# A change to a kernel

A Trainium2 kernel in raw Bass. Each change is traced through the code before it is run; then its result is given, and at the end why.

## The inputs

From the reference program:

~~~python
D_MODEL = 2048
BATCH = 1
SEQ = 256
DEPTH = 1
CHUNK = 64
D_MIX = D_MODEL
D_LRU = D_MIX // 2
N_LRU_HEADS = 8
LRU_HEAD_DIM = D_LRU // N_LRU_HEADS
D_SC = D_MIX - D_LRU
N_SC_GROUPS = 16
SC_GROUP_DIM = D_SC // N_SC_GROUPS
LRU_CONV_W = 4
SC_CONV_W = 3
RG_C = 8.0
D_FF = 5632
EPS = 1e-6
D_IN = 2 * D_LRU + 3 * D_SC
kernel_name = "hybrid_rglru_shortconv_macaron_block"
_drawn_inputs = setup_inputs
def setup_inputs(seed: int = 0) -> dict:
    key = jax.random.key(seed)
    ks = jax.random.split(key, 32)
    f32 = jnp.float32
    def nrm(k, shape, fan_in):
        return jax.random.normal(k, shape, f32) * (fan_in ** -0.5)
    def gain(k, shape):
        return 1.0 + 0.05 * jax.random.normal(k, shape, f32)
    L = DEPTH
    u = jax.random.uniform(ks[20], (L, D_LRU), f32, 0.9, 0.999)
    a0 = u ** (1.0 / RG_C)
    lam = jnp.log(a0) - jnp.log1p(-a0)
    return {
        "x": jax.random.normal(ks[0], (BATCH, SEQ, D_MODEL), f32),
        "ffn1_pre_g": gain(ks[1], (L, D_MODEL)),
        "ffn1_w_gate": nrm(ks[2], (L, D_MODEL, D_FF), D_MODEL),
        "ffn1_w_up": nrm(ks[3], (L, D_MODEL, D_FF), D_MODEL),
        "ffn1_w_down": nrm(ks[4], (L, D_FF, D_MODEL), D_FF),
        "ffn1_post_g": gain(ks[5], (L, D_MODEL)),
        "mix_pre_g": gain(ks[6], (L, D_MODEL)),
        "w_in": nrm(ks[7], (L, D_MODEL, D_IN), D_MODEL),
        "lru_conv_w": nrm(ks[8], (L, LRU_CONV_W, D_LRU), LRU_CONV_W),
        "lru_conv_b": 0.01 * jax.random.normal(ks[9], (L, D_LRU), f32),
        "lru_w_r": nrm(ks[10], (L, N_LRU_HEADS, LRU_HEAD_DIM, LRU_HEAD_DIM), LRU_HEAD_DIM),
        "lru_b_r": 0.01 * jax.random.normal(ks[11], (L, N_LRU_HEADS, LRU_HEAD_DIM), f32),
        "lru_w_i": nrm(ks[12], (L, N_LRU_HEADS, LRU_HEAD_DIM, LRU_HEAD_DIM), LRU_HEAD_DIM),
        "lru_b_i": 0.01 * jax.random.normal(ks[13], (L, N_LRU_HEADS, LRU_HEAD_DIM), f32),
        "lru_lambda": lam,
        "sc_conv_w": nrm(ks[14], (L, SC_CONV_W, D_SC), SC_CONV_W),
        "w_out": nrm(ks[15], (L, D_MIX, D_MODEL), D_MIX),
        "mix_post_g": gain(ks[16], (L, D_MODEL)),
        "ffn2_pre_g": gain(ks[17], (L, D_MODEL)),
        "ffn2_w_gate": nrm(ks[18], (L, D_MODEL, D_FF), D_MODEL),
        "ffn2_w_up": nrm(ks[19], (L, D_MODEL, D_FF), D_MODEL),
        "ffn2_w_down": nrm(ks[21], (L, D_FF, D_MODEL), D_FF),
        "ffn2_post_g": gain(ks[22], (L, D_MODEL)),
    }
def setup_inputs(seed=0):
    import zlib
    import numpy as np
    out = dict(_drawn_inputs(seed))
    spreads = {}
    factors = {'lru_conv_b': 3.309, 'lru_b_r': 64.0, 'lru_b_i': 52.549, 'ffn2_post_g': 3.577}
    for name, (base, spread) in spreads.items():
        noise = np.random.default_rng([zlib.crc32(name.encode()), seed]).standard_normal(out[name].shape)
        drawn = base * np.exp(spread * noise) if base else spread * noise
        out[name] = __import__('jax').numpy.asarray(drawn.astype(out[name].dtype))
    for name, factor in factors.items():
        out[name] = (out[name] * factor).astype(out[name].dtype)
    return out
~~~

## The kernel

This version passes the check below. Parts that the changes do not touch are left out, as marked.

~~~python
import concourse.bass as bass
from concourse import mybir
from contextlib import ExitStack
import math
P = 128
TOK = 2
W = 512
GK = 2
SLOTS = 4
EPS = 1e-6
def hybrid_block_kernel(nc, x, f1_pre, f1_wg, f1_wu, f1_wd, f1_post, mix_pre, w_in, conv_w, conv_b,
                        w_r, b_r, w_i, b_i, lam, sc_w, w_out, mix_post, f2_pre, f2_wg, f2_wu, f2_wd,
# ... lines 13 to 37 left out
    before, uses, last_use, count = [], [], [None] * SLOTS, [0] * SLOTS
# ... lines 39 to 108 left out
    with ctx:
# ... lines 110 to 218 left out
        def bank(n, width=W, start=0):
# ... lines 220 to 278 left out
        unit_hi, unit_lo = sem("unit_hi"), sem("unit_lo")
        unit_used = sem("unit_used")
        sums_done = sem("sums_done")
        t_hi_done, t_lo_done = sem("t_hi_done"), sem("t_lo_done")
        bank_done = sem("bank_done")
        m1_out = sem("m1_out")
        evac = sem("evac")
        act_ready = sem("act_ready")
        pair_hid = sem("pair_hid")
        hT_out = sem("hT_out")
        x32_done = sem("x32_done")
        form_sum, form_hi, form_lo = sem("form_sum"), sem("form_hi"), sem("form_lo")
        resid_kept, resid_back = sem("resid_kept"), sem("resid_back")
        d_full = [sem(f"d_full{n}") for n in range(4)]
        d_hi_done, d_lo_done, d_used = sem("d_hi_done"), sem("d_lo_done"), sem("d_used")
        d_sums = sem("d_sums")
        d_b12 = [sem(f"d_b12_{n}") for n in range(2)]
        d_pair = [sem(f"d_pair{n}") for n in range(2)]
        d_u1 = sem("d_u1")
        dsum_hi_done, dsum_lo_done = sem("dsum_hi_done"), sem("dsum_lo_done")
        d_form, d_form_hi, d_form_lo = sem("d_form"), sem("d_form_hi"), sem("d_form_lo")
        n1_done, n1_out = sem("n1_done"), sem("n1_out")
        n6_done, n7_done = sem("n6_done"), sem("n7_done")
        rest_ready = sem("rest_ready")
        rest_added = sem("rest_added")
        kept_out = sem("kept_out")
        pair_done = sem("pair_done")
        def seven(q, p):
            return p in SEVEN[q[1]]
        def d_loaded(f, p):
            loads = [32 if g in DS else 16 for g in range(p % 4, NU, 4)]
            return f * sum(loads) + sum(loads[:p // 4 + 1])
        def pair_sem(f, g):
            return (ds_count(f, g) - 1) % 2
        def d_pair_sum(f, g):
            n = (ND - NF_D) * f + DS.index(g)
            return d_pair[n % 2], 16 * (n // 2 + 1)
        def u1_by_dve(f, g):
            return g >= GF and g in DS
        def u1_count(f, g):
            return NF_D * f + DS.index(g) - (ND - NF_D) + 1
        def d_pairs(f, g):
            return 16 * ((ds_count(f, g) - 1) // 2 + 1)
        def d_count(f, p):
            return NU * f + p + 1
        def ds_count(f, p):
            return ND * f + DS.index(p) + 1
        def unit_count(f, q, p):
            return lin(q, GP, UNITS * f + p + 1)
        def turns(q, a, b):
            it, c = q
            return b if isinstance(it, int) else it * a + b
        def seven_place(q, p):
            return first_seven[q[1]] + SEVEN[q[1]].index(p)
        def seven_count(f, q, p):
            return turns(q, turn_sevens, NS * f + seven_place(q, p) + 1)
        def sums_count(f, q, p, back=0):
            return turns(q, 2 * turn_sevens, 2 * (NS * f + seven_place(q, p) + 1) - back)
        def seven_sem(q, p):
            return seven_place(q, p) % 2
        def pair_count(f, q, p):
            units = [p in SEVEN[c] for c in range(HALVES)]
            return turns(q, 16 * sum(units[1:1 + TURN]), 16 * (sum(units) * f + sum(units[:q[1] + 1])))
        def raw_loads(c, p):
            return [32 if r in SEVEN[c] else 16 for r in range(p % 4, p + 1, 4)]
        def raw_count(f, q, p):
            halves = [sum(raw_loads(c, p % 4 + 4)) for c in range(HALVES)]
            return turns(q, sum(halves[1:1 + TURN]),
                         sum(halves) * f + sum(halves[:q[1]]) + sum(raw_loads(q[1], p)))
        def two_back(f, q, p):
            n = seven_place(q, p) - 2
            c = max(c for c in range(HALVES) if first_seven[c] <= n)
            return unit_count(f, (q[0], c), SEVEN[c][n - first_seven[c]])
        BLOCKS = [(0, 0), (0, 1), (1, 0), (1, 1), (0, 2), (0, 3), (1, 2), (1, 3)]
        NBLK = len(BLOCKS)
        CONV_W, CONV_B, B_R, B_I, LAM, SC_W = (
            3 * KD + HEADS * n for n in (0, TAPS_A, TAPS_A + 1, TAPS_A + 2, TAPS_A + 3, TAPS_A + 4))
        HI_FIRST = ("split:0 hi:0 split:1 hi:1 split:2 split:3 hi:2 hi:3 split:4 hi:4 split:5 hi:5 "
                    "split:6 split:7 hi:6 hi:7")
        LO_FIRST = HI_FIRST.replace("hi", "lo")
        HI = ("square:0 split:0 hi:0 split:1 split:2 square:1 hi:1 split:3 hi:2 hi:3 split:4 hi:4 "
              "split:5 hi:5 split:6 split:7 hi:6 hi:7")
# ... lines 361 to 367 stand in the diff
        Z = [(kind, jc) for kinds in (("gate", "lru"), ("c", "x", "b")) for jc in range(JC) for kind in kinds]
        Z_COL = {kind: n * DL for n, kind in enumerate(("lru", "gate", "b", "c", "x"))}
        NZ = len(Z)
        Z_SCALE = {(q + 1, 3 if q else 5): q for q in range(NZ)}
        Z_TAKE = {(q + 2, 0): q for q in range(NZ - 1)}
        del Z_TAKE[8, 0]
        Z_TAKE[8, 3] = 6
        Z_TAKE[NZ, 5] = NZ - 1
        Y_PART = {(6, 6): 0, (8, 0): 1, (8, 5): 2, (NZ, 5): 3}
        block = ctx.enter_context(nc.Block())
        @block.sync
        def _(sync):
            def load(pl, j, src):
                s = pl.slot(j)
                if not pl.first(j):
                    sync.wait_ge(lo_ready, pl.freed(j))
                sync.dma_start(raw[:, s], src).then_inc(raw_full[s], 16)
            def load_gain(g, first=0, end=D):
                sync.dma_start(gpost[:, first:end], g[:, first:end].broadcast_to([P, end - first])).then_inc(gpost_in, 16)
            def load_small_b():
                row = 0
                for a, n in ((mix_pre[0].rearrange("(k p) -> k p", p=P), KD), (f2_pre[0].rearrange("(k p) -> k p", p=P), KD)):
                    sync.dma_start(small_b[row:row + n, :], a).then_inc(small_b_in, 16)
                    row += n
                for a, n in ((conv_w[0].rearrange("t (k p) -> (t k) p", p=P), TAPS_A),
                             (conv_b[0].rearrange("(k p) -> k p", p=P), 1), (b_r[0], 1), (b_i[0], 1),
                             (lam[0].rearrange("(k p) -> k p", p=P), 1),
                             (sc_w[0].rearrange("t (k p) -> (t k) p", p=P), TAPS_B)):
                    sync.dma_start(small_b[row:row + n * HEADS, :], a).then_inc(small_b_in, 16)
                    row += n * HEADS
            def load_chunk(pl, w, c, js):
                for j in js:
                    load(pl, j, w[:, GK * j:GK * j + GK, columns(c)])
            def ffn(f):
                up, down = starts[f"up{f + 1}"], starts[f"down{f + 1}"]
                w_gate, w_up, w_down = ffn_w[f]
                for j in range(GP):
                    load_chunk(Place(up), w_gate, 0, [j])
                    for k in (X_LOADS[j] if f == 0 else ()):
                        t, c = BLOCKS[k]
                        sync.dma_start(resid[:, t, columns(c)], x_v[:, t, columns(c)]).then_inc(x_in[k], 16)
                if f == 0:
                    load_small_b()
                for j in range(GP):
                    load_chunk(Place(up + GP), w_up, 0, [j])
                    if f == 1 and j == 3:
                        sync.wait_ge(resid_new, 2 * NBLK)
                        sync.dma_start(keep, resid[:]).then_inc(resid_kept, 16)
                load_half(f, w_gate, (0, 0))
                with sync.Fori(0, (HALVES - 2) // TURN) as it:
                    for c in range(1, 1 + TURN):
                        load_half(f, (w_gate, w_up)[c % 2], (it, c))
                load_half(f, w_up, (0, HALVES - 1))
                for g in range(NU):
                    if g < 4:
                        sync.wait_ge(unit_used, unit_count(f, (0, HALVES - 1), 4 + g))
                    else:
                        sync.wait_ge(d_used, d_count(f, g - 4))
                    if g == DS[ND - NF_D - 1] + 4:
                        load_gain((f1_post, f2_post)[f], 0, 2 * W)
                    first = 2 * W * (g // GF)
                    k, b = GK * KK[g], d_raw[d_place(g)]
                    if g in DS:
                        sync.dma_start(b[:, B12], w_down[:, k + 1, first + W:first + 2 * W]
                                       ).then_inc(d_b12[pair_sem(f, g)], 16)
                        sync.dma_start(b[:, B21:B22 + 1].rearrange("p n c -> p (n c)"),
                                       w_down[:, k, first:first + 2 * W]).then_inc(d_full[g % 4], 16)
                        sync.dma_start(b[:, B11], w_down[:, k + 1, first:first + W]).then_inc(d_full[g % 4], 16)
                    else:
                        sync.dma_start(b.rearrange("p (k n) c -> p k (n c)", k=GK),
                                       w_down[:, k:k + GK, first:first + 2 * W]).then_inc(d_full[g % 4], 16)
                pl = Place(down)
                for j in range(2 * SLOTS):
                    if j < SLOTS:
                        if j % 2 == 0:
                            sync.wait_ge(d_used, d_count(f, NU - 4 + j // 2))
                        sync.dma_start(raw[:, pl.slot(j)], w_down[:, GK * j:GK * j + GK, columns(2)]
                                       ).then_inc(raw_full[pl.slot(j)], 16)
                    else:
                        load(pl, j, w_down[:, GK * (j - SLOTS):GK * (j - SLOTS) + GK, columns(3)])
# ... lines 448 to 507 left out
        def _(pool):
# ... lines 509 to 514 left out
            def splits(r):
                pl = Place(starts[PHASE[r]])
                for j in POOL_SPLITS[r]:
# ... lines 518 to 577 left out
        def _(act):
# ... lines 579 to 583 left out
            def split(pl, j):
# ... lines 585 to 628 left out
            def hand_over(r):
                pl = Place(starts[PHASE[r]])
                act.wait_ge(cst_ready, min(r, 1) + 1)
                for what, n in order(HI_FIRST if r == 0 else HI):
                    if what == "split":
                        split(pl, n)
# ... lines 635 to 656 left out
            def first_chunks(f):
                pl = Place(starts[f"up{f + 1}"])
                for j in range(GP, 2 * GP):
# ... lines 660 to 664 left out
                    split(pl, j)
# ... lines 666 to 742 left out
            def summed_chunks(g0, n_groups, hook):
                with act.Fori(0, NC - 1) as it:
                    pl = Place(g0 + n_groups, it, n_groups)
                    for j in range(n_groups):
# ... lines 747 to 750 left out
                        split(pl, j)
            def ffn(f):
# ... lines 753 to 801 left out
                for j in range(SLOTS):
                    split(last, j)
                first_sum_out(f, 1)
                for j in range(SLOTS, 2 * SLOTS):
                    split(last, j)
# ... lines 807 to 903 left out
            for q in range(1, NZ):
                for j in range(GP):
                    mixer_steps(q, j)
                    split(Place(starts["in"] + GP * q), j)
            for j in range(GP):
                mixer_steps(NZ, j)
                split(Place(starts["out"]), j)
# ... lines 911 to 915 left out
        def _(dve):
# ... lines 917 to 922 left out
            def split(pl, j):
# ... lines 924 to 940 left out
            def update(d, n, t, c):
# ... lines 942 to 960 left out
            def hand_over(r):
                pl = Place(starts[PHASE[r]])
                for what, n in order((LO_FIRST, LO, LO)[r]):
                    if what == "split":
                        if n - 1 in POOL_SPLITS[r]:
                            dve.wait_ge(lo_ready, pl.count(n - 1))
                        split(pl, n)
                    elif what == "lo":
# ... lines 969 to 975 left out
                    else:
                        update(r - 1, n, *BLOCKS[n])
# ... lines 978 to 1021 left out
            def first_chunks(f):
                pl = Place(starts[f"up{f + 1}"])
                for j in range(GP, 2 * GP):
# ... lines 1025 to 1028 left out
                    split(pl, j)
# ... lines 1030 to 1120 left out
            def summed_chunks(d, g0, n_groups, hook):
                with dve.Fori(0, NC - 1) as it:
                    for j in range(n_groups):
# ... lines 1124 to 1126 left out
                        split(Place(g0 + n_groups, it, n_groups), j)
            def ffn(f):
# ... lines 1129 to 1190 left out
                for j in range(SLOTS):
                    split(last, j)
# ... lines 1193 to 1195 left out
                for j in range(SLOTS, 2 * SLOTS):
                    split(last, j)
# ... lines 1198 to 1399 left out
            for q in range(1, NZ):
                for j in range(GP):
                    mixer_steps(q, j)
                    split(Place(starts["in"] + GP * q), j)
            for j in range(GP):
                mixer_steps(NZ, j)
                split(Place(starts["out"]), j)
# ... lines 1407 to 1410 left out
            for t in range(TOK):
                gain_bank(2, NC - 1, t)
                post_norm(2, t)
                for c in range(NC):
                    update(2, NC * t + c, t, c)
        @block.tensor
        def _(pe):
            te = nc.tensor
            def products(pl, j, hi, lo, kt, t, dst, start, stop, onto=False):
                s = pl.slot(j)
                for k in range(GK):
                    xh, xl = hi[:, kt + k, part(t)], lo[:, kt + k, part(t)]
# ... lines 1423 to 1427 left out
            def group(pl, j, hi, lo, jk, n_groups, banks):
                pe.wait_ge(lo_ready, pl.count(j))
                for t in range(TOK):
                    last = products(pl, j, hi, lo, GK * jk, t, banks[t], jk == 0, jk == n_groups - 1)
                last.then_inc(w_used, 1)
            def last_groups(pl, j0, hi, lo, n_groups, banks, at_group=None, r=None):
                for t in range(TOK):
                    for j in range(j0, n_groups):
# ... lines 1436 to 1441 left out
                        last = products(pl, j, hi, lo, GK * j, t, banks[t], j == 0, j == n_groups - 1)
# ... lines 1443 to 1511 left out
            def three(dst, xs, hi, lo, start, stop):
                te.matmul(dst, xs[0], hi, start=start, stop=False)
                te.matmul(dst, xs[0], lo, start=False, stop=False)
# ... lines 1515 to 1766 left out
~~~

## The check

Each version is built for the chip and then run in the instruction-level simulator with its race detector on. The run must end, and the outputs must be finite and agree with the reference within bounds. A version can fail by a data race, a semaphore race, a deadlock, NaN or inf, wrong values, a read of memory that it has not written, or a refusal by the build. The simulator fills memory that was never written with NaN and refuses most reads of bytes that still belong to an earlier tile.

## Change 1, to the kernel above

~~~diff
--- before.py
+++ after.py
@@ -361,7 +361,7 @@
         LO = ("part:0 part:1 post:0 update:0 update:1 split:0 lo:0 split:1 post:1 split:2 update:2 lo:1 update:3 "
               "lo:2 update:4 lo:3 bank:0 update:5 split:4 lo:4 bank:1 update:6 lo:5 split:6 "
               "update:7 split:7 lo:6 lo:7")
-        POOL_SPLITS = ((), (3, 5), (3, 5))
+        POOL_SPLITS = ((), (), ())
         def order(steps):
             return [(what, int(n)) for what, n in (step.split(":") for step in steps.split())]
         PHASE = ("up1", "in", "up2")
~~~

### Trace

1. The diff has one hunk. `POOL_SPLITS` goes from `((), (3, 5), (3, 5))` to `((), (), ())`. It touches the GpSimd loop in `splits(r)`, the guarded wait in VectorE's `hand_over(r)`, the semaphore `lo_ready`, and weight groups 3 and 5 of phases `in` (r = 1) and `up2` (r = 2). `LO`, `HI`, `HI_FIRST` and `LO_FIRST` are unchanged. No shape, bank or allocation changes.

2. Who splits which group in each hand-over, before the change?
- r = 0: VectorE runs `LO_FIRST`, which holds split:0 to split:7, all eight. `POOL_SPLITS[0]` is empty, so this round is untouched.
- r = 1, 2: VectorE runs `LO`. Its split steps, read in order, are split:0, split:1, split:2, split:4, split:6, split:7. Groups 3 and 5 are missing.
- GpSimd runs `for j in POOL_SPLITS[r]:`, so j = 3 and 5: exactly the two groups missing from `LO`.
- ScalarE runs `HI`, with split:0 to split:7, its own half of each group.
The low half of groups 3 and 5 therefore belongs to GpSimd in rounds 1 and 2.

3. After the change the GpSimd loop runs zero trips for every r. Does VectorE take the two groups over? Its loop is `for what, n in order((LO_FIRST, LO, LO)[r])`, driven by the string alone, and `LO` still lacks split:3 and split:5. `POOL_SPLITS` enters VectorE's code only in `if n - 1 in POOL_SPLITS[r]`. So no engine performs the low split of groups 3 and 5 in phases `in` and `up2`.

4. Waits removed with the block. On VectorE, `dve.wait_ge(lo_ready, pl.count(n - 1))` was emitted for n = 4 and n = 6; both go. On GpSimd, whatever waits the loop body held go too. The bodies of both `split` functions and of the GpSimd loop are left out.

5. Does GpSimd's split increment `lo_ready`? In the passing code VectorE, before split:4, waits for `lo_ready >= pl.count(3)`, having itself split only 0, 1, 2. TensorE's `group` opens with `pe.wait_ge(lo_ready, pl.count(j))`, so `pl.count(j)` is the value that marks group j as split. VectorE blocks at that wait and cannot supply the increment for group 3; the test is keyed on `POOL_SPLITS`, which points to GpSimd as the supplier. Removing the loop removes two increments per round.

6. Is `pl.count` adjusted by `POOL_SPLITS`? The tables `before, uses, last_use, count` and `Place` are set up from line 38, and `POOL_SPLITS` is assigned near line 364, later and inside `with ctx`. The class body is left out. The printed wait on `pl.count(3)` counts a GpSimd group like any other, so the thresholds count every group.

7. Run round 1 with base value B of `lo_ready`, where `pl.count(j)` = B + j + 1 at one increment a group.
- split:0, 1, 2 bring `lo_ready` to B + 3.
- The sync queue's `load` waits `sync.wait_ge(lo_ready, pl.freed(j))` before reusing a slot. With `SLOTS = 4`, group 4 reuses group 0's raw slot (needs B + 1), group 5 needs B + 2, group 6 needs B + 3, group 7 reuses group 3's slot and needs B + 4.
- VectorE's split:4 needs load 4, which is issued. It may also need TensorE to release the low slot of group 0 through `w_used`; that wait is left out. If it runs, `lo_ready` reaches B + 4, the value meant for group 3.

8. What follows from B + 4? TensorE's wait for `pl.count(3)` passes on the increment of group 4. Matmuls of group 3 then read a low slot that still holds an earlier group's low weights from phase `down1`: written memory, finite, wrong. That slot's last writer is an earlier VectorE split, covered by the `lo_ready` count, so no unordered write stands against this read. Load 7 overwrites group 3's raw slot; ScalarE's read of it precedes the increment only through VectorE's waits, which are left out. ScalarE's split:3 comes before split:4 in `HI`, so a wait by VectorE on ScalarE's split:4 would close it. A data race is possible here, not shown.

9. Continue to the end of the round. split:6 gives B + 5 and split:7 gives B + 6; the round needs B + 8. TensorE's wait for `pl.count(4)` = B + 5 now needs split:6. In the next chunk VectorE runs `split(Place(starts["in"] + GP * q), j)`: group 8 gives B + 7, group 9 needs its load, which reuses group 5's slot (B + 6, met), group 10 needs B + 7, group 11 needs B + 8. The loads limp on two behind, but slot reuse binds to TensorE: split of group g overwrites the slot of group g − 4, released by `w_used`, while TensorE's group g − 4 needs only the split of g − 2. A deficit of two can thus be carried.

10. Round 2 removes two more, a deficit of four, equal to `SLOTS`. Load g then waits for a count that only the split of group g itself supplies, and that split needs the load: a cycle. Independently, TensorE's waits for the final groups of `out` exceed what VectorE can give before it needs TensorE's results, and the total of increments ends four below the last `pl.count`.

11. Weighing. The shortfall on `lo_ready` is certain on every schedule, and the run cannot end, so wrong values from step 8 are never compared. A race on a raw slot, or a shifted read meeting a later split, is possible earlier but rests on unseen waits. The forecast is a hang, at the latest in phase `up2`.

Verdict before the run: it deadlocks (chance of passing: 2 in 100).

### Result

The version deadlocked.

~~~text
DeadlockException: Deadlock detected!
simulate(): machine quiescent with 27 timeline(s) still parked — deadlock:
  core 0 I-10309: parked on SemWait { wait: SyncWait { sync_type: semaphore, id: 105, ant_name: Some("lo_ready"), wait_mode: sem_ge_imm, wait_value: Some(28), wait_reg: None }, receive_overhead_ns: 12 }
  core 0 I-1834: parked on SemWait { wait: SyncWait { sync_type: semaphore, id: 137, ant_name: Some("mean_pre"), wait_mode: sem_ge_imm, wait_value: Some(2), wait_reg: None }, receive_overhead_ns: 35 }
  core 0 I-2893: parked on SemWait { wait: SyncWait { sync_type: semaphore, id: 106, ant_name: Some("w_used"), wait_mode: sem_ge_imm, wait_value: Some(25), wait_reg: None }, receive_overhead_ns: 8 }
[cut]
~~~

## Trying a fix

Step 3 found the fault. By the printed loops, `in` likely starts after 16 + 8 groups: `lo_ready` 28 is then `pl.count(3)` and `w_used` 25 the release of group 0, likely awaited by split:4. So round 1 already stops; `LO` lacks split:3 and split:5.

~~~diff
--- before.py
+++ after.py
@@ -360,5 +360,5 @@
               "split:5 hi:5 split:6 split:7 hi:6 hi:7")
         LO = ("part:0 part:1 post:0 update:0 update:1 split:0 lo:0 split:1 post:1 split:2 update:2 lo:1 update:3 "
-              "lo:2 update:4 lo:3 bank:0 update:5 split:4 lo:4 bank:1 update:6 lo:5 split:6 "
+              "split:3 lo:2 update:4 lo:3 bank:0 update:5 split:4 lo:4 bank:1 update:6 split:5 lo:5 split:6 "
               "update:7 split:7 lo:6 lo:7")
         POOL_SPLITS = ((), (), ())
~~~

VectorE now splits all eight groups in ascending order in both rounds, so every `lo_ready` threshold is supplied. Each new split stands before the `lo` step whose `hi` partner follows the same split in `HI`, so it should add no cyclic wait. The risk is in left-out code: a count keyed on GpSimd's share, or a TensorE order that frees group 1 later than split:5 needs. Neither seems likely. Chance of passing: 88 in 100.

The patched version passed the check.

The pass confirms that supplying split:3 and split:5 in ascending order ends the hang. It does not settle the base of phase `in` or split:4 as the waiter, since the lines that decide both are left out; nor were the two insertions tested apart. The fault is cured: VectorE does the work and gives the increments in GpSimd's place. The patched version was not run on a chip.

## Why change 1 failed

The deciding rule comes from the code: `pe.wait_ge(lo_ready, pl.count(j))` counts every group, whichever engine splits it. In the passing kernel `POOL_SPLITS` and `LO` together covered all eight groups, and GpSimd's loop filled both gaps.

A chip would hang too (not run): the Trainium skill, "Debugging Trainium Hangs", lists unsatisfiable semaphore waits as a cause of hangs.

The trace in hindsight. Steps 3 and 5 decided it.

Step 9's "A deficit of two can thus be carried" is false: the run stops, likely at group 3 of phase `in`, in round 1. The deficit of four in step 10 is then not reached.

The result bears on step 7's doubt: split:4 likely does wait for TensorE to release group 0, and TensorE likely does so only after its wait for group 3, so step 9's "TensorE's group g − 4 needs only the split of g − 2" likely fails there. Step 8's stale read and possible race were then likely not reached; none was reported. Steps 5 to 9 rested on left-out bodies of `split`, `Place` and the GpSimd loop.

To carry over. When a change empties one engine's share of a work list, check that another list takes over the same items and their semaphore increments, or that nothing still needs them. Then test the first missing count against the slot-release waits, since the cycle can close there.
